# A change to a kernel

A Trainium2 kernel in raw Bass. Each change is traced through the code before it is run; then its result is given, and at the end why.

## The inputs

From the reference program:

~~~python
D_MODEL = 1024
BATCH = 1
SEQ = 512
DEPTH = 1
CTX_LEN = 256
GRID_W = 64
EPS = 1e-6
CHUNK = 128
A_GROUPS = 8
A_WIDTH = 1024
A_GROUP_DIM = A_WIDTH // A_GROUPS
N_HEADS = 16
N_KV_HEADS = 4
HEAD_DIM = 64
B_WIDTH = N_HEADS * HEAD_DIM
KV_WIDTH = N_KV_HEADS * HEAD_DIM
WINDOW = 128
BLOCK = 128
ROPE_BASE = 10000.0
N_EXPERTS = 16
CAPACITY_FACTOR = 2
D_EXPERT = 2048
OFF_U = 0
OFF_VA = OFF_U + A_WIDTH
OFF_Q = OFF_VA + A_WIDTH
OFF_K = OFF_Q + B_WIDTH
OFF_VB = OFF_K + KV_WIDTH
OFF_GATE = OFF_VB + KV_WIDTH
IN_COLS = OFF_GATE + 2 * D_MODEL
N_META = 16
N_DIR = 2
RWKV_HEADS = 8
RWKV_WIDTH = RWKV_HEADS * HEAD_DIM
DECAY_LORA = 64
ICL_LORA = 64
GATE_LORA = 160
LNX_EPS = 64e-5
ATTN_Q_HEADS = 8
ATTN_KV_HEADS = 2
ATTN_GROUP = ATTN_Q_HEADS // ATTN_KV_HEADS
ATTN_Q_WIDTH = ATTN_Q_HEADS * HEAD_DIM
ATTN_KV_WIDTH = ATTN_KV_HEADS * HEAD_DIM
Q_BLOCK = 128
ROPE_THETA = 10000.0
AXIS_DIM = HEAD_DIM // 2
AXIS_FREQS = AXIS_DIM // 2
D_FF = 4 * D_MODEL
NORM_EPS = 1e-6
def setup_inputs(seed=0):
    out = dict(first_inputs(seed))
    for name, value in second_inputs(seed + 1).items():
        if name != "x":
            out[name + "_2"] = value
    for name, value in third_inputs(seed + 2).items():
        if name != "x":
            out[name + "_3"] = value
    return out
def setup_inputs(seed=0):
    import zlib
    import numpy as np
    out = dict(_drawn_inputs(seed))
    spreads = {}
    factors = {'norm1_g': 2.829,
     'b_merge_gate': 8.0,
     'gmlp_ln_g': 4.497,
     'gmlp_ln_b': 8.0,
     'b_spatial': 8.0,
     'attn_sink': 64.0,
     'norm2_g': 3.139,
     'k_norm_g_2': 2.892,
     'pre_norm_3': 8.0,
     'post_norm_3': 8.0,
     'even_conv_b_3': 64.0,
     'ret_gn_3': 200.0,
     'q_a_norm_3': 8.0,
     'kv_a_norm_3': 8.0}
    for name, (base, spread) in spreads.items():
        noise = np.random.default_rng([zlib.crc32(name.encode()), seed]).standard_normal(out[name].shape)
        drawn = base * np.exp(spread * noise) if base else spread * noise
        out[name] = __import__('jax').numpy.asarray(drawn.astype(out[name].dtype))
    for name, factor in factors.items():
        out[name] = (out[name] * factor).astype(out[name].dtype)
    return out
~~~

## The kernel

This version passes the check below. Parts that the changes do not touch are left out, as marked.

~~~python
from contextlib import ExitStack, contextmanager
import numpy as np
import concourse.bass as bass
from concourse import mybir
ALU = mybir.AluOpType
ACT = mybir.ActivationFunctionType
AX = mybir.AxisListType
F32 = mybir.dt.float32
I32 = mybir.dt.int32
P = 128
D = 1024
KC = D // P
SEQ = 512
# ... lines 14 to 54 left out
    before = np.where(a[None] >= a[:, None], 0, neg)
    after = np.where(a[None] <= a[:, None], 0, neg)
# ... lines 57 to 60 left out
    before = [p < f, p > f]
# ... lines 62 to 106 left out
class Chain:
    def __init__(self, engine, count):
        self.engine, self.count = engine, count
    def __call__(self, ins):
        ins.then_inc(self.count.sem, self.count.add(1))
        self.engine.wait_ge(self.count.sem, self.count.at(self.count.sent))
class Core:
# ... lines 114 to 118 left out
        self.slabs = sb("slabs", [P, 7 * self.slab_cols])
# ... lines 120 to 126 left out
        self.small = sb("small", [P, 64])
        self.work = sb("work", [P, 2300])
        self.psum = ctx.enter_context(nc.psum_tensor("banks", [P, BANKS * 512], F32))
# ... lines 130 to 174 left out
    def col(self, name, i, rows=slice(0, P)):
        at = self.pcols[name] + i
        return self.param[rows, at:at + 1]
    def use_params(self, which, at=0):
        first = at
# ... lines 180 to 209 left out
        self.slot, self.turn, self.before, last, turns = [], [], [], {}, [0] * slots
# ... lines 211 to 245 left out
class DenseStage:
    def __init__(self, core, jobs, banks=range(BANKS), before=(), lanes=(), loads=(), pool_too=False):
        self.pool_too, self.later = pool_too, 0
        self.core, self.banks, self.before, self.lanes, self.loads = core, list(banks), before, lanes, loads
        self.ready = {}
        self.emptied = {"act": core.read_act, "dve": core.read_dve}
        self.work, self.units, self.first = [], [], {}
# ... lines 253 to 272 left out
    def after(self, name, i, other, j, by=1):
# ... lines 274 to 279 left out
        core = self.core
# ... lines 281 to 305 left out
        core = self.core
# ... lines 307 to 320 left out
    def woven(self, name, engine, main):
# ... lines 322 to 325 left out
        lanes = [(skip + later, (step for side in sides for step in side.steps(name, engine))) for skip, sides in self.lanes]
# ... lines 327 to 333 left out
    def run(self):
        core = self.core
        with core.stage() as block:
            @block.tensor
            def _(pe):
                self.woven("pe", pe, self.tensor(pe))
            @block.sync
            def _(sp):
                for dst, src in self.loads:
                    sp.dma_start(dst, src).then_inc(core.loaded.sem, core.loaded.add(16))
                core.done = self.last_tile + 1
                core.issue_weights(sp, core.done)
                if self.transfers:
                    self.transfers(sp)
                if self.loads:
                    sp.wait_ge(core.loaded.sem, core.loaded.at(16 * len(self.loads)))
            @block.scalar
            def _(act):
                self.woven("act", act, self.evictions("act", act))
            @block.vector
            def _(dve):
                self.woven("dve", dve, self.evictions("dve", dve))
            if self.pool_too:
                @block.gpsimd
                def _(pool):
                    self.woven("pool", pool, self.units)
# ... lines 360 to 402 left out
class Norm(Side):
    def __init__(self, core, sems, x, kc, tokens, squares, out, gain, n, eps=1e-6, shift=None, square=None, post=None, banks=(0, 2, 6),
                 keep=None, root_at=32):
        self.parted = False
        self.core, self.s, self.x, self.kc, self.tokens, self.squares, self.out = core, core.side[sems], x, kc, tokens, squares, out
# ... lines 408 to 425 left out
    def pe_sums(self, pe):
        core, s, mm, tokens = self.core, self.s, self.core.nc.tensor.matmul, self.tokens
# ... lines 428 to 438 left out
        pe.wait_ge(s["kept"].sem, s["kept"].at(1))
        for i, (t0, m) in enumerate(token_tiles(tokens)):
# ... lines 441 to 444 left out
        core, s, mm, tokens = self.core, self.s, self.core.nc.tensor.matmul, self.tokens
        if not self.parted:
            pe.wait_ge(s["inverse"].sem, s["inverse"].at(1))
        for i, (t0, m) in enumerate(token_tiles(tokens)):
# ... lines 449 to 452 left out
    def act_sums(self, act):
        core, s, nc, tokens = self.core, self.s, self.core.nc, self.tokens
# ... lines 455 to 460 left out
        nc.scalar.copy(self.keep[rows], self.part[rows]).then_inc(s["kept"].sem, s["kept"].add(1))
# ... lines 462 to 464 left out
        ins = root(core, self.root[:, 0:full], self.sums[:, 0:full], self.n, self.eps)
# ... lines 466 to 480 left out
        core, s, nc, tokens = self.core, self.s, self.core.nc, self.tokens
# ... lines 482 to 489 left out
        ins = nc.vector.reciprocal(self.root[:, 0:full], self.root[:, 0:full])
# ... lines 491 to 503 left out
                self.post(k).then_inc(s["step"].sem, s["step"].add(1))
# ... lines 505 to 544 left out
class TwoNorms(Side):
    def __init__(self, core, sems, x, squares, gain_squared, gain, out, keeps, root, meta=None):
        self.core, self.s, self.x, self.squares, self.gain_squared, self.gain, self.out = core, core.side[sems], x, squares, gain_squared, gain, out
        self.keeps, self.meta = keeps, meta
        self.part, self.sums, self.second = core.bank[0:2], core.bank[2], core.bank[3]
        self.first, self.both, self.spread_meta = core.bank[5], core.bank[7], core.bank[6][:, SEQ - META:SEQ]
# ... lines 551 to 553 left out
    def pe(self, pe):
        core, s, mm = self.core, self.s, self.core.nc.tensor.matmul
# ... lines 556 to 567 left out
        for i, kept in enumerate(("kept", "shifted")):
            pe.wait_ge(s[kept].sem, s[kept].at(1))
# ... lines 570 to 580 left out
    def act(self, act):
        core, s, nc = self.core, self.s, self.core.nc
        act.wait_ge(s["summed"].sem, s["summed"].at(1))
        nc.scalar.copy(self.keeps[0], self.part[0]).then_inc(s["kept"].sem, s["kept"].add(1))
# ... lines 585 to 593 left out
        step = Chain(dve, s["step"])
# ... lines 595 to 630 left out
        self.core, self.s, self.x, self.gain, self.out = core, core.side[sems], x, gain, out
# ... lines 632 to 636 left out
        core, s, mm, ident = self.core, self.s, self.core.nc.tensor.matmul, self.core.c("common", "ident")
# ... lines 638 to 649 left out
class HeadNorm(Side):
    def __init__(self, core, sems, x, chunks, tokens, squares, keep, sel, pick, per, n, eps, gain, out, banks, root, first=None,
                 after=None, scale=None, floor=None):
        self.after, self.scale, self.floor = after, scale, floor
        self.core, self.s, self.x, self.chunks, self.tokens, self.squares, self.keep = core, core.side[sems], x, chunks, tokens, squares, keep
# ... lines 655 to 658 left out
        self.first = first
        tiles = token_tiles(tokens)
        self.col = lambda t, c: (t * chunks + c) * per
    def pe(self, pe):
        core, s, mm, tokens, per = self.core, self.s, self.core.nc.tensor.matmul, self.tokens, self.per
        for i, cs in enumerate(self.groups):
            if i:
                pe.wait_ge(s["kept"].sem, s["kept"].at(i))
# ... lines 667 to 673 left out
            pe.wait_ge(s["kept"].sem, s["kept"].at(i + 1))
# ... lines 675 to 695 left out
    def act(self, act):
        core, s, nc, tokens = self.core, self.s, self.core.nc, self.tokens
        for i, cs in enumerate(self.groups):
# ... lines 699 to 706 left out
            nc.scalar.copy(self.keep[rows], self.part[rows]).then_inc(s["kept"].sem, s["kept"].add(1))
# ... lines 708 to 711 left out
        ins = root(core, self.root[:, 0:self.col(full, 0)], self.sums[:, 0:self.col(full, 0)], self.n, self.eps)
# ... lines 713 to 719 left out
        core, s, nc, tokens = self.core, self.s, self.core.nc, self.tokens
# ... lines 721 to 731 left out
            ins.then_inc(s["step"].sem, s["step"].add(1))
            dve.wait_ge(s["step"].sem, s["step"].at(1))
# ... lines 734 to 747 left out
        self.core, self.s, self.x, self.chunks, self.tokens, self.sel, self.n = core, core.side[sems], x, chunks, tokens, sel, n
        self.sums = [core.psum[:, 512 * b:512 * b + tokens] for b in banks]
    def pe(self, pe):
        core, s = self.core, self.s
# ... lines 752 to 770 left out
    def __init__(self, core, sems, x, chunks, tokens, rot, cos, sin, banks, tmp, first=None):
        self.core, self.s, self.x, self.chunks, self.tokens = core, core.side[sems], x, chunks, tokens
        self.rot, self.cos, self.sin, self.first, self.running = rot, cos, sin, first, {}
# ... lines 774 to 776 left out
        core, s = self.core, self.s
# ... lines 778 to 790 left out
        core, s, nc = self.core, self.s, self.core.nc
        step = Chain(dve, s["step"])
# ... lines 793 to 819 left out
        self.core, self.s, self.x, self.out, self.chunks, self.tokens, self.first = core, core.side[sems], x, out, chunks, tokens, first
        self.swapped = [core.psum[:, 512 * b:512 * b + tokens] for b in banks]
    def pe(self, pe):
        core, s = self.core, self.s
# ... lines 824 to 855 left out
    return core.nc.scalar.activation(out, sums, ACT.Sqrt, scale=1.0 / n, bias=core.eps[eps][0:out.shape[0]])
# ... lines 857 to 870 left out
def attention(core, pairs, scale, rows, probs, dv, base=0, gate=None, rest=None):
# ... lines 872 to 877 left out
        core.att[k] for k in ("s_ready", "s_read", "m_ready", "e_ready", "n_ready", "t_ready", "t_read", "o_ready", "o_read"))
    score = [core.psum[:, 1024 * h:1024 * (h + 1)] for h in range(2)]
    turned, result = core.psum[:, 4 * 512:7 * 512], core.bank[7]
    TAIL, R = 1024, 1280
# ... lines 882 to 1039 left out
        self.core, self.rows, self.bank, self.at, self.evicted, self.slots = core, rows, bank, at, evicted, slots
    def pe(self, pe):
        core, mm = self.core, self.core.nc.tensor.matmul
# ... lines 1043 to 1059 left out
        self.core, self.va, self.u, self.ws, self.bsB, self.mixed, self.consts, self.sums, self.square = core, va, u, ws, bsB, mixed, consts, sums, square
        self.banks, self.u_ready, self.va_ready = [core.bank[b] for b in banks], u_ready, va_ready
        self.mean, self.var = core.small[:, 24:28], core.small[:, 28:32]
    def pe(self, pe):
        core, m, mm = self.core, self.core.mix, self.core.nc.tensor.matmul
# ... lines 1065 to 1083 left out
        core, m, nc = self.core, self.core.mix, self.core.nc
# ... lines 1085 to 1104 left out
        core, m, nc = self.core, self.core.mix, self.core.nc
        step = Chain(dve, m["step"])
# ... lines 1107 to 1145 left out
class ModulationRows:
    def __init__(self, core, name, silu, kept, i):
        self.core, self.silu, self.kept, self.i = core, silu, kept, i
# ... lines 1149 to 1167 left out
    def act(self, act):
# ... lines 1169 to 1172 left out
        core.nc.scalar.copy(self.kept(self.i), self.bank).then_inc(core.seven["ada"].sem, core.seven["ada"].add(1))
# ... lines 1174 to 1198 left out
def first_block(core):
    nc, dram = core.nc, core.dram
    X, H, S2, S3, S4, S5, S6 = [s[:, :].rearrange("p (k t) -> p k t", k=KC) for s in core.slab]
# ... lines 1202 to 1375 left out
    SevenStage(core, parts, banks=range(5), loads=[(ws, dram["w_spatial"]), (bsB, dram["b_spatial"].partition_broadcast(P))],
               lanes=[(0, [ada]), (0, [rope_k, Idle(1), swap_k, Idle(1), swap_c]), (12, [channel]),
# ... lines 1378 to 1473 left out
class Router(Side):
# ... lines 1475 to 1490 left out
    def pe(self, pe):
# ... lines 1492 to 1517 left out
        pe.wait_ge(s["kept"].sem, s["kept"].at(1))
# ... lines 1519 to 1521 left out
        pe.wait_ge(s["kept"].sem, s["kept"].at(2))
# ... lines 1523 to 1536 left out
    def act(self, act):
        core, nc, s = self.core, self.core.nc, self.s
        act.wait_ge(s["summed"].sem, s["summed"].at(1))
        nc.scalar.copy(self.partial, self.raw).then_inc(s["kept"].sem, s["kept"].add(1))
        act.wait_ge(s["summed"].sem, s["summed"].at(2))
        nc.scalar.copy(self.keep, self.part).then_inc(s["kept"].sem, s["kept"].add(1))
# ... lines 1543 to 1552 left out
    def dve(self, dve):
# ... lines 1554 to 1556 left out
        step = Chain(dve, core.dve_step)
# ... lines 1558 to 1579 left out
def experts(core, x, xtok, rank, aff, iota, gain, shift):
# ... lines 1581 to 1605 left out
    with core.stage() as block:
# ... lines 1607 to 1740 left out
        def _(dve):
# ... lines 1742 to 1777 left out
            def gains_of_second():
                step = Chain(dve, core.dve_step)
                mu, own = (lambda name: core.param[:, core.pcols[name]:core.pcols[name] + 16]), core.small[:, 0:16]
                eight = lambda name: core.param[:, core.pcols[name]:core.pcols[name] + 8]
                dve.wait_ge(core.loaded.sem, core.loaded.at(16 * len(ahead_of)))
                step(nc.vector.tensor_tensor(own, mu("mu0"), mu("mu1"), ALU.add))
                nc.vector.tensor_scalar(own, own, -1.0, 1.0, ALU.mult, ALU.add)
# ... lines 1785 to 1871 left out
def second_block(core):
    nc, dram = core.nc, core.dram
    X, H, S2, S3, S4, S5, S6 = [s.rearrange("p (k t) -> p k t", k=KC) for s in core.slab]
# ... lines 1875 to 1877 left out
    of_h = lambda kk: H[:, kk, :]
    small, gains = core.small, core.gains
    raw, z = [S2, S3], [S4, S5]
    own, shifted = small[:, 0:16], core.dve_step
    def shift(dve, ch, t0, t1):
        if t1 < T:
            return
        step = Chain(dve, shifted)
        rows = slice(0, P if ch < 15 else 32)
        p_, z_ = raw[ch // KC][rows, ch % KC, :], z[ch // KC][rows, ch % KC, :]
        step(nc.vector.tensor_scalar(z_, p_, own[rows, ch:ch + 1], None, ALU.mult))
        step(nc.vector.scalar_tensor_tensor(out=z_[:, 1:T], in0=p_[:, 0:T - 1], scalar=core.col("mu0", ch, rows),
                                            in1=z_[:, 1:T], op0=ALU.mult, op1=ALU.add))
        step(nc.vector.scalar_tensor_tensor(out=z_[:, 0:T - 1], in0=p_[:, 1:T], scalar=core.col("mu1", ch, rows),
                                            in1=z_[:, 0:T - 1], op0=ALU.mult, op1=ALU.add))
    keep_raw = lambda eng, ps, ch, t0, t1: nc.scalar.copy(raw[ch // KC][0:ps.shape[0], ch % KC, t0:t1], ps)
# ... lines 1894 to 1896 left out
    norms = TwoNorms(core, 0, X[:, :, META:], S6[:, :, 0:SEQ], gains[:, 0:8], gains[:, 8:16], H[:, :, META:],
                     [core.rstd[:, 0:SEQ], core.slab[4][:, 0:SEQ]], small[:, 32:48],
                     (X[:, :, 0:META], H[:, :, 0:META], meta_gain, core.work[:, 2 * RW:2 * RW + KC * META].rearrange("p (k t) -> p k t", k=KC)))
# ... lines 1900 to 1908 left out
    first = FirstNorm(norms, lambda k: core.col("final", k))
    unit_keys = HeadNorm(core, 2, S4[:, 4:8], 4, T, S6[:, 4:8], core.rstd[:, :], core.c("common", "halves32"), core.c("common", "pick8"), 2, 1, 0.0,
                         lambda c: gains[:, 16 + c:17 + c], S6[:, 4:8], (6, 5, 6), core.work[:, 2 * RW + 2 * WIDE:2 * RW + 2 * WIDE + 50],
                         first=lambda act, c: act.wait_ge(shifted.sem, shifted.at(3 * (5 + c))), scale=lambda c: core.col("k_k", c), floor=1e-12)
# ... lines 1913 to 1919 left out
    flat = lambda t: Carve(t[:, :, :].rearrange("p k c -> p (k c)"))
    of_keys, of_receptances, of_values, fourth = flat(slot_of("rwkv_k")), flat(slot_of("rwkv_r")), flat(slot_of("rwkv_v")), flat(core.ring[SLOTS - 1])
    c = Carve(core.slabs[:, core.slab_cols:4 * core.slab_cols])
    slots = [RwkvSlot({"AR": fourth, "H": fourth, "BK": of_keys, "Vp": of_keys, "PC": of_keys, "G": of_receptances, "Rhat": of_receptances}),
             RwkvSlot({n: c for n in ("AR", "BK", "G", "H", "Rhat", "Vp", "PC")})]
# ... lines 1925 to 1931 left out
    def factor_inputs(what, engine):
# ... lines 1933 to 1936 left out
        if what == "constants":
            k_a = core.param[:, core.pcols["k_a"]:core.pcols["k_a"] + 4]
            step = Chain(engine, core.rwkv["step"])
# ... lines 1940 to 1957 left out
    ahead_of_tiles.place_free = used_weights
    DenseStage(core, [("rwkv_gates", units_of(of_h, T, keep_raw, post=("dve", shift), first=12)),
# ... lines 1960 to 1962 left out
               banks=range(4), before=[norms], loads=loads, lanes=[(1, [first]), (10, [gates, unit_keys]), (16, [ahead_of_tiles])], pool_too=True).run()
# ... lines 1964 to 1974 left out
    def kv_groups(c0, cw):
        for a, b in halves:
            yield (P, b - a, lambda w, kc, kk, a=a, b=b: (w[:, kc, 0:P], H[:, kk, a:b]), "act",
                   lambda eng, ps, a=a, b=b: nc.scalar.copy(k[:, 0, a:b], ps))
        yield from token_groups(H, T, P, P, lambda eng, ps, t, c0: nc.vector.tensor_copy(v[0:ps.shape[0], t, :], ps), "dve")
    again = NormAgain(core, 0, X, small[:, 32:48], lambda k: core.col("mix_g", k), H)
    y, bonus = S4[:, 0:4], S5[:, 0:4]
    def gated_output(dve, c):
        step = Chain(dve, outputs.s["step"])
        step(nc.vector.scalar_tensor_tensor(out=y[:, c, :], in0=y[:, c, :], scalar=core.col("lnx_b", c), in1=bonus[:, c, :], op0=ALU.add, op1=ALU.add))
        step(nc.vector.tensor_tensor(ya[:, c, :], y[:, c, :], g[:, c, :], ALU.mult))
    centred = Centre(core, 2, y, 4, T, core.c("common", "head"), 64, (3, 6))
    outputs = HeadNorm(core, 3, y, 4, T, S5[:, 4:8], core.rstd[:, :], core.c("common", "halves32"), core.c("common", "pick8"), 2, 64, 64e-5,
                       lambda c: core.col("lnx_g", c), y, (3, 5, 6), small[:, 0:50],
                       first=lambda act, c: act.wait_ge(centred.s["chunk"].sem, centred.s["chunk"].at(c + 1)), after=gated_output)
    qk = S2[:, 0:5]
    normed = HeadNorm(core, 1, qk, 5, T, core.slab[3][:, 640:640 + 5 * T].rearrange("p (c t) -> p c t", c=5), core.rstd[:, :],
                      core.c("common", "halves32"), core.c("common", "pick8"), 2, 64, 1e-6, lambda c: core.col("qg" if c < 4 else "kg", 0), qk,
                      (3, 5, 6), small[:, 0:50])
# ... lines 1994 to 2003 left out
    DenseStage(core, [("q2", units_of(of_h, T, copy_to(core, q))), ("kv2", kv_groups)], banks=(0, 1, 2), before=[again],
               lanes=[(0, [centred, outputs])]).run()
    turned.first = lambda pe, c: pe.wait_ge(normed.s["chunk"].sem, normed.s["chunk"].at(5))
    free, pair_of = Carve(spare[:, :, :].rearrange("p k c -> p (k c)")), lambda t, c: t[:, c:c + 2, :]
    scratch = Carve(core.work[:, T:])
    input_sums = [*(free(2 * T) for _ in range(3)), core.slab[2][:, 6 * T:8 * T]]
    in_halves = lambda k, a, b: H[:, 4 * k:4 * k + 4, a:b]
    def gate(name, to, i, **how):
        at = lambda p: pair_of(to, 4 * i + 2 * p)
        return SevenProducts(core, f"{name}{i}", in_halves, T, input_sums, scratch, at,
                             lambda act, p: nc.scalar.activation(at(p), at(p), ACT.Sigmoid), **how)
    scratch = Carve(core.work[:, T:])
    gates = [gate("gb2", gb, 1)]
    for name, to, i in (("ga2", ga, 1), ("gb2", gb, 0), ("ga2", ga, 0)):
        scratch = Carve(core.work[:, T:])
        gates.append(gate(name, to, i, plain=False, sums_of=gates[0]))
    SevenStage(core, gates, banks=(0, 1, 2), lanes=[(2, [normed, turned, Idle(2), other])]).run()
# ... lines 2021 to 2036 left out
    def joined(eng, ps, ch, t0, t1):
        nc.vector.tensor_tensor(gb[:, ch, t0:t1], ps, gb[:, ch, t0:t1], ALU.mult).then_inc(core.dve_step.sem, core.dve_step.add(1))
        nc.vector.wait_ge(core.dve_step.sem, core.dve_step.at(core.dve_step.sent))
        return nc.vector.tensor_tensor(ga[:, ch, t0:t1], ga[:, ch, t0:t1], gb[:, ch, t0:t1], ALU.add)
    gated = lambda eng, ps, ch, t0, t1: nc.vector.tensor_tensor(ga[:, ch, t0:t1], ps, ga[:, ch, t0:t1], ALU.mult)
    DenseStage(core, [("pa2", units_of(lambda kk: ya[:, kk, :], T, gated, "dve")), ("pb2", units_of(lambda kk: yb[:, kk, :], T, joined, "dve"))]).run()
    raw = [pair_of(S2, 2 * i) for i in range(2)]
    added = lambda dve, p: nc.vector.tensor_tensor(pair_of(X, 2 * p), raw[p % 2], pair_of(X, 2 * p), ALU.add)
    SevenStage(core, [SevenProducts(core, "wo2", lambda k, a, b: ga[:, 4 * k:4 * k + 4, a:b], T, core.slab[5], Carve(core.slab[6]), lambda p: raw[p % 2],
                                    added, "dve", behind=lambda act, p: nc.scalar.activation(pair_of(S3, 2 * p), pair_of(X, 2 * p), ACT.Square))]).run()
# ... lines 2047 to 2057 left out
    normed = Norm(core, 0, X, KC, T, S3, H, lambda c: core.col("ffn_g", c), D)
    flat = Carve(spare[:, :, :].rearrange("p k c -> p (k c)"))
    normed_h = core.side[0]["chunk"]
    up = SevenProducts(core, "ff1", lambda k, a, b: H[:, 4 * k:4 * k + 4, a:b], T, core.slab[6], flat, lambda p: hidden[:, 2 * p:2 * p + 2, :],
                       relu_squared, ready=lambda dve: dve.wait_ge(normed_h.sem, normed_h.at(KC)))
    ring4 = spare[:, :, :].rearrange("p k c -> p (k c)")[:, 0:15 * T // 2].rearrange("p (k t) -> p k t", k=15)
    down = DeepProducts(core, "ff2", hidden, T, X, S6, H, ring4, core.rstd[:, 0:T // 2], Carve(core.work), up)
    SevenStage(core, [up, down], before=[normed], loads=loads, lanes=[(10, [Angles(core, 1, where, core.work[:, SEQ:2 * SEQ], len(loads))])]).run()
class SevenStage(DenseStage):
    def __init__(self, core, parts, before=(), lanes=(), loads=(), banks=range(BANKS), pool_too=False):
        self.core, self.parts, self.before, self.lanes, self.loads, self.pool_too = core, parts, before, lanes, loads, pool_too
        self.units = range(sum(4 * part.count for part in parts)) if pool_too else ()
        self.last_tile = parts[-1].last_tile
        self.transfers, self.later = None, 1
        uses, done = [], {}
        for part in parts:
            done = part.follow(done, uses, [core.bank[b] for b in banks])
    def tensor(self, pe):
        for i, part in enumerate(self.parts):
            yield from part.pe(pe, self.before if i == 0 else ())
    def evictions(self, which, engine):
        for part in self.parts:
            yield from part.act(engine) if which == "act" else part.dve(engine)
class SevenProducts:
    ORDER = (4, 1, 6, 7, 2, 5, 3)
    READ = {4: "held", 1: "copied", 6: "u2", 7: "u3", 2: "out11", 5: "out22", 3: "out12"}
    def __init__(self, core, name, x, tokens, sums, scratch, out, post=None, by="act", ready=None, x_ready=None, plain=True, behind=None, sums_of=None,
                 rows=False, scaled=None):
        self.core, self.name, self.out, self.post, self.by, self.plain = core, name, out, post, by, int(plain)
        self.behind, self.sums_of, self.rows, self.scaled = behind, sums_of, rows, scaled
        wide = 2 * P if rows else P
        self.next_sums, self.sums_made = None, False
        self.gate, self.late, self.hands_on, self.place_free = None, None, False, lambda engine, p: None
# ... lines 2091 to 2108 left out
        self.s1 = [self.of_bank(scratch(self.bank_cols)) for _ in range(2)]
        self.u2, self.u3 = (self.of_bank(scratch(self.bank_cols)) for _ in range(2))
# ... lines 2111 to 2123 left out
    def follow(self, done, uses, banks):
# ... lines 2125 to 2135 left out
        totals.update(product=7 * new - finals, sums=0 if self.sums_of else 1, plain=4 * self.plain, plain_read=4 * self.plain, rows=self.count if self.post else 0,
# ... lines 2137 to 2151 left out
    def pair_done(self, engine, p):
        if self.post:
            self.after(engine, "rows", p + 1)
        elif p < self.plain:
            self.after(engine, "plain_read", 4)
        else:
            self.after(engine, "out12", p - self.plain + 1)
# ... lines 2159 to 2173 left out
    def pe(self, pe, before):
# ... lines 2175 to 2196 left out
        for p in range(self.plain, self.count):
# ... lines 2198 to 2201 left out
            if nth == 1 and not self.sums_of:
# ... lines 2203 to 2224 left out
    def act(self, act):
# ... lines 2226 to 2234 left out
        for p in range(self.plain, self.count):
# ... lines 2236 to 2240 left out
            self.place_free(act, p)
# ... lines 2242 to 2271 left out
    def make_sums(self, dve):
        tt, step = self.core.nc.vector.tensor_tensor, Chain(dve, self.core.seven["step"])
# ... lines 2274 to 2282 left out
    def dve(self, dve):
        core, nc = self.core, self.core.nc
        tt = nc.vector.tensor_tensor
        if not self.sums_of and not self.sums_made:
# ... lines 2287 to 2293 left out
        for p in range(self.plain, self.count):
# ... lines 2295 to 2307 left out
            self.place_free(dve, p)
# ... lines 2309 to 2341 left out
class DeepProducts:
    def __init__(self, core, name, x, tokens, out, T3, T2, T4, T4_last, scratch, up):
# ... lines 2344 to 2352 left out
        self.s1, self.u2, self.u3 = (scratch(n) for _ in range(3))
# ... lines 2354 to 2412 left out
    def dve(self, dve):
        core, s, nc = self.core, self.core.deep, self.core.nc
        tt = nc.vector.tensor_tensor
        step = Chain(dve, s["step"])
# ... lines 2417 to 2442 left out
        for i, (q, t, tile, A) in enumerate(self.tiles):
            X = lambda a, b: self.out[:, 2 * q + a, self.halves[b][0]:self.halves[b][1]]
# ... lines 2445 to 2490 left out
class Carve:
    def __init__(self, region):
        self.region, self.at = region, 0
    def __call__(self, n):
        self.at += n
        assert self.at <= self.region.shape[1]
        return self.region[:, self.at - n:self.at]
# ... lines 2498 to 2500 left out
class RwkvStream:
    def __init__(self, core, i, square, early, late):
# ... lines 2503 to 2506 left out
        take = Carve(square)
# ... lines 2508 to 2511 left out
        take = Carve(early)
# ... lines 2513 to 2516 left out
class RwkvSlot:
    def __init__(self, homes):
        sizes = {"AR": 4 * WIDE, "BK": 4 * WIDE, "G": 2 * NBLK * 64, "H": 2 * NBLK * 64, "Rhat": 2 * WIDE, "Vp": WIDE, "PC": 2 * NBLK}
        m = {name: homes[name](size) for name, size in sizes.items()}
        self.AR, self.BK = (m[n].rearrange("p (d j t) -> p d j t", d=2, j=2) for n in ("AR", "BK"))
        self.G, self.Hs = (m[n].rearrange("p (d b c) -> p d b c", d=2, c=64) for n in ("G", "H"))
        self.Rhat, self.Vp = m["Rhat"].rearrange("p (d t) -> p d t", d=2), m["Vp"]
        self.PC = m["PC"].rearrange("p (d b) -> p d b", d=2)
class RwkvPiece:
# ... lines 2526 to 2530 left out
    def col(self, name):
        return self.core.col(name, self.m)
# ... lines 2533 to 2567 left out
class Factors(Side):
    def __init__(self, core, w, p, lora, wd_ad, icl, t1, t2, goes_on, bank):
        self.core, self.w, self.p, self.lora, self.wd_ad, self.icl, self.t1, self.t2, self.goes_on, self.bank = (
            core, w, p, lora, wd_ad, icl, t1, t2, goes_on, bank)
        self.one_less = core.small[:, 16:20]
# ... lines 2573 to 2575 left out
    def place_free(self, name, engine):
# ... lines 2577 to 2600 left out
    def act(self, act):
        core, w, p, nc, r = self.core, self.w, self.p, self.core.nc, self.core.rwkv
        T, icl = TOK2, self.icl
        mix = lambda d, to: nc.scalar.activation(to, icl[:, d, 0:T], ACT.Identity, bias=self.one_less[:, w.m:w.m + 1], scale=w.col("k_a"))
        self.place_free("act", act)
        for j, (dst, bias) in enumerate(((w.BK[:, :, 1], "w0"), (icl, "a0"))):
            for d in range(2):
                for s, (a, b) in enumerate(self.halves):
# ... lines 2609 to 2612 left out
                    nc.scalar.activation(dst[:, d, a:b], self.bank[:, 0:b - a], ACT.Sigmoid,
                                         bias=core.col(bias, 4 * d + w.m)).then_inc(r["gate_read"].sem, r["gate_read"].add(1))
# ... lines 2615 to 2622 left out
        ins = mix(1, self.t1)
# ... lines 2624 to 2637 left out
    def pool(self, pool):
        w, p, nc, r, T = self.w, self.p, self.core.nc, self.core.rwkv, TOK2
        self.place_free("pool", pool)
# ... lines 2641 to 2646 left out
    def dve(self, dve):
        core, w, p, nc, r, T = self.core, self.w, self.p, self.core.nc, self.core.rwkv, TOK2
        tt, icl, t1, t2, goes_on = nc.vector.tensor_tensor, self.icl, self.t1, self.t2, self.goes_on
        step = Chain(dve, r["step"])
# ... lines 2651 to 2655 left out
        self.place_free("dve", dve)
# ... lines 2657 to 2684 left out
        step(tt(t1, t1, w.k, ALU.mult))
# ... lines 2686 to 2688 left out
        step(tt(w.BK[:, 1, 1, 0:T], t1, w.BK[:, 1, 0, 0:T], ALU.mult))
# ... lines 2690 to 2693 left out
        step(tt(t2, t1, t2, ALU.add))
        nc.vector.scalar_tensor_tensor(out=t2, in0=t2, scalar=w.col("r_k"), in1=w.r, op0=ALU.mult,
# ... lines 2696 to 2703 left out
def recurrence(core, pieces, streams, factors, ahead):
# ... lines 2705 to 2738 left out
    def run(name, engine, tiles, scan):
        in_turn([*(tiles(st, plan.start[i], plan.jobs[i]) for i, st in enumerate(streams)),
                 in_rounds([(at, scan(p, w)) for p, (at, w) in enumerate(zip(scan_at, pieces))]),
                 in_rounds([(at, f.steps(name, engine)) for at, f in zip(pre_at, factors)])])
    for p, f in enumerate(factors):
        if p:
            f.place_free = lambda name, engine, p=p: tiles_done(engine, p - 1)
    with core.stage() as block:
# ... lines 2747 to 2752 left out
        def _(pe):
# ... lines 2754 to 2874 left out
            run("pe", pe, tiles, scan)
        @block.scalar
        def _(act):
# ... lines 2878 to 2921 left out
            run("act", act, tiles, scan)
        @block.gpsimd
        def _(pool):
# ... lines 2925 to 2953 left out
            run("pool", pool, tiles, scan)
        @block.vector
        def _(dve):
# ... lines 2957 to 2968 left out
            def tiles(st, start, jobs):
                yield from idle_until(0, start)
                for i, parts in enumerate(jobs):
# ... lines 2972 to 2976 left out
                    tile_step = Chain(dve, st.dve_step)
# ... lines 2978 to 3013 left out
            run("dve", dve, tiles, scan)
# ... lines 3015 to 3017 left out
def plan_third(core):
# ... lines 3019 to 3021 left out
    for name, n in (("qk3", 1024), ("v3", D), ("gret", D), ("cb", D), ("cc", D), ("cx", D), ("gconv", D)):
        core.third_cols[name] = (at, at + n)
        at += n
    for name in ("qk3", "cc", "v3", "cx", "gconv", "gret", "cb"):
# ... lines 3026 to 3046 left out
class Angles(Side):
# ... lines 3048 to 3060 left out
    def dve(self, dve):
        core, nc, ang, turns = self.core, self.core.nc, self.ang, self.where
        step = Chain(dve, self.s["step"])
# ... lines 3064 to 3076 left out
            step(nc.vector.scalar_tensor_tensor(out=to, in0=turns, scalar=-TURN[0], in1=ang, op0=ALU.mult, op1=ALU.add))
            yield
            for part in TURN[1:]:
                step(nc.vector.scalar_tensor_tensor(out=to, in0=turns, scalar=-part, in1=to, op0=ALU.mult, op1=ALU.add))
                yield
            if ahead:
                step(nc.vector.tensor_scalar(to, to, HALF_PI, None, ALU.add))
                yield
            nc.vector.tensor_scalar(to, to, 3.1415925, -3.1415925, ALU.min, ALU.max).then_inc(self.s["step"].sem, self.s["step"].add(1))
            yield
        dve.wait_ge(self.s["step"].sem, self.s["step"].at(self.s["step"].sent))
        nc.vector.tensor_tensor(core.gains[:, 0:8], eight("final2"), eight("final2"), ALU.mult)
        nc.vector.tensor_tensor(core.gains[:, 8:16], eight("final2"), eight("pre"), ALU.mult).then_inc(self.s["shifted"].sem, self.s["shifted"].add(1))
        yield
def third_block(core, out):
    nc, dram = core.nc, core.dram
    slabs = [s.rearrange("p (k t) -> p k t", k=KC) for s in core.slab]
    x = slabs[0][:, :, META:]
    H, S2, S3, S4, S5, S6 = [s[:, :, 0:SEQ] for s in slabs[1:]]
    spare = core.ring[SLOTS - 1][:, :, :]
    c = lambda name: core.c("third", name)
    sin, cos = core.work[:, 1276:1788], core.work[:, 1788:2300]
    qk, R = S2, S2
    v = core.slab[3][:, 0:4 * D].rearrange("p (t c) -> p t c", t=4)
    norms = TwoNorms(core, 0, x, slabs[6][:, :, META:], core.gains[:, 0:8], core.gains[:, 8:16], H, [core.rstd[:, 0:SEQ], core.work[:, 0:SEQ]],
                     core.small[:, 32:48])
    two = lambda t, p: t[:, 2 * p:2 * p + 2, :]
    in_halves = lambda t: lambda k, a, b: t[:, 4 * k:4 * k + 4, a:b]
# ... lines 3105 to 3126 stand in the diff
    normed_h = norms.s["chunk"]
    scratch = Carve(flat[5])
    qk3 = SevenProducts(core, "qk3", in_halves(H), SEQ, flat[4], scratch, lambda p: two(qk, p), ready=lambda dve: dve.wait_ge(normed_h.sem, normed_h.at(KC)))
    cc = SevenProducts(core, "cc", in_halves(H), SEQ, flat[4], scratch, lambda p: two(u, p), plain=False, sums_of=qk3)
    rotated.first = lambda pe, c: qk3.pair_done(pe, c // 2)
    SevenStage(core, [qk3, cc], banks=range(5), before=[norms],
               lanes=[(1, [FirstNorm(norms, lambda k: core.col("final2", k))]), (16, [rotated])]).run()
# ... lines 3134 to 3144 stand in the diff
        nc.vector.tensor_tensor(two(conv, p), two(conv, p), two(u, p), ALU.mult).then_inc(gated.sem, gated.add(1))
    def gate_retention(dve, p):
        dve.wait_ge(normed.s["chunk"].sem, normed.s["chunk"].at(2 * p + 2))
        nc.vector.tensor_tensor(two(R, p), two(R, p), two(u, p), ALU.mult).then_inc(gated.sem, gated.add(1))
    def times_conv(dve, p):
        dve.wait_ge(gated.sem, gated.at(p + 1))
        return nc.vector.tensor_tensor(two(conv, p), two(conv, p), two(u, p), ALU.mult)
# ... lines 3152 to 3165 stand in the diff
        return Norm(core, 0, y, KC, SEQ, squares, y, lambda k: core.col("post", KC * i + k), D,
                    post=lambda k: nc.vector.tensor_tensor(x[:, k, :], x[:, k, :], y[:, k, :], ALU.add))
    SevenStage(core, [SevenProducts(core, "wo3", lambda k, a, b: (R, conv)[k][:, :, a:b], SEQ, core.slabs[:, 5 * core.slab_cols:], Carve(flat[1]),
                                    lambda p: two(S4, p), square_of(S4, S3))]).run()
    first = added(S4, S3, 0)
    pre = Norm(core, 1, x, KC, SEQ, S3, H, lambda k: core.col("pre", KC + k), D, square="act")
    pre.x_ready = lambda act, k: act.wait_ge(first.s["step"].sem, first.s["step"].at(k + 1))
    cq, ckv, kr, gate = S2[:, 0:3], S2[:, 3:5], S2[:, 5:6], spare
    latents = [Norm(core, 2, cq, 3, SEQ, S6, cq, lambda k: core.col("qa", k), 384, square="act", banks=(4, 5, 6), root_at=37),
               Norm(core, 3, ckv, 2, SEQ, S6[:, 3:5], ckv, lambda k: core.col("kva", k), 256, square="act", banks=(4, 5, 6), root_at=37)]
    turn = Rope(core, 4, kr, 1, SEQ, core.c("common", "rot32"), cos, sin, (7,), core.work[:, 0:512])
    normed_h = core.side[1]["chunk"]
    scratch = Carve(flat[5])
    latent = SevenProducts(core, "latent", in_halves(H), SEQ, flat[4], scratch, lambda p: two(S2, p),
                           ready=lambda dve: dve.wait_ge(normed_h.sem, normed_h.at(KC)))
    gates = SevenProducts(core, "gate3", in_halves(H), SEQ, flat[4], scratch, lambda p: two(gate, p),
                          lambda act, p: nc.scalar.activation(two(gate, p), two(gate, p), ACT.Silu), plain=False, sums_of=latent)
    for side, c0 in ((latents[0], 0), (latents[1], 3)):
        side.x_ready = lambda act, k, c0=c0: latent.pair_done(act, (c0 + k) // 2)
    turn.first = lambda pe, k: latent.pair_done(pe, 2)
    SevenStage(core, [latent, gates], banks=range(4), before=[first, pre], lanes=[(13, [*latents, turn])]).run()
    qn, qr, kn = S3, S4, S5
    v = core.slab[6][:, 0:4 * D].rearrange("p (t c) -> p t c", t=4)
    def qb_groups(c0, cw):
        for h in range(2):
            yield (P, SEQ, lambda w, k, kk, at=P * h: (w[:, k, at:at + P], cq[:, kk, :]), "act",
                   lambda eng, ps, h=c0 // 192 + h: nc.scalar.copy(qn[:, h, :], ps))
# ... lines 3193 to 3201 left out
    stage = DenseStage(core, [("qb", qb_groups), ("kvb", kvb_groups)], banks=range(6), lanes=[(12, [turn])])
    turn.first = lambda pe, j: stage.wait_evicted(pe, "qb", 3 * j + 2)
    stage.run()
# ... lines 3205 to 3217 left out
    SevenStage(core, [SevenProducts(core, "wo4", in_halves(qn), SEQ, flat[4], Carve(flat[6]), lambda p: two(S5, p), square_of(S5, S2))]).run()
# ... lines 3219 to 3238 left out
class Retention(Side):
    def __init__(self, core, values_ready, q, k, v, R):
        self.core, self.values_ready, self.q, self.k, self.v, self.R = core, values_ready, q, k, v, R
# ... lines 3242 to 3249 left out
    def all_taken(self, engine, c):
# ... lines 3251 to 3292 left out
    def act(self, act):
        r, nc = self.core.ret, self.core.nc
        by4 = lambda t: t.rearrange("p (m i) -> p m i", m=4)
        for n in range(4):
# ... lines 3297 to 3299 left out
            for h in range(2):
                ins = nc.scalar.copy(self.R[:, h:8:2, n * P:(n + 1) * P], by4(self.values[h]))
# ... lines 3302 to 3400 left out
~~~

## The check

Each version is built for the chip and then run in the instruction-level simulator with its race detector on. The run must end, and the outputs must be finite and agree with the reference within bounds. A version can fail by a data race, a semaphore race, a deadlock, NaN or inf, wrong values, a read of memory that it has not written, or a refusal by the build. The simulator fills memory that was never written with NaN and refuses most reads of bytes that still belong to an earlier tile.

## Change 1, to the kernel above

~~~diff
--- before.py
+++ after.py
@@ -3105,22 +3105,15 @@
     flat = [t[:, :] for t in core.slab]
     u, conv = S6, spare
     conv_done, tap = core.dve_step, (lambda j, k: core.col("conv_w", j * KC + k))
-    def convolve(dve, k, t0, t1):
-        step = Chain(dve, conv_done)
-        step(nc.vector.tensor_scalar(conv[:, k, :], u[:, k, :], tap(2, k), core.col("conv_b", k), ALU.mult, ALU.add))
-        for j, back in ((1, 1), (0, 2)):
-            step(nc.vector.scalar_tensor_tensor(out=conv[:, k, back:], in0=u[:, k, 0:SEQ - back], scalar=tap(j, k), in1=conv[:, k, back:],
-                                                op0=ALU.mult, op1=ALU.add))
     def into_conv(dve, p):
         step = Chain(dve, conv_done)
         step(nc.vector.tensor_tensor(two(u, p), two(conv, p), two(u, p), ALU.mult))
         for k in (2 * p, 2 * p + 1):
-            if k < KC - 1:
-                step(nc.vector.tensor_scalar(conv[:, k, :], u[:, k, :], tap(2, k), core.col("conv_b", k), ALU.mult, ALU.add))
-                step(nc.vector.scalar_tensor_tensor(out=conv[:, k, 1:], in0=u[:, k, 0:SEQ - 1], scalar=tap(1, k), in1=conv[:, k, 1:],
-                                                    op0=ALU.mult, op1=ALU.add))
-                ins = nc.vector.scalar_tensor_tensor(out=conv[:, k, 2:], in0=u[:, k, 0:SEQ - 2], scalar=tap(0, k), in1=conv[:, k, 2:],
-                                                     op0=ALU.mult, op1=ALU.add)
+            step(nc.vector.tensor_scalar(conv[:, k, :], u[:, k, :], tap(2, k), core.col("conv_b", k), ALU.mult, ALU.add))
+            step(nc.vector.scalar_tensor_tensor(out=conv[:, k, 1:], in0=u[:, k, 0:SEQ - 1], scalar=tap(1, k), in1=conv[:, k, 1:],
+                                                op0=ALU.mult, op1=ALU.add))
+            ins = nc.vector.scalar_tensor_tensor(out=conv[:, k, 2:], in0=u[:, k, 0:SEQ - 2], scalar=tap(0, k), in1=conv[:, k, 2:],
+                                                 op0=ALU.mult, op1=ALU.add)
         return ins
     rotated = Rope(core, 2, qk, KC, SEQ, core.c("common", "rot32"), cos, sin, (6, 7), core.work[:, 0:512])
     kept = Retention(core, lambda pe: v3.pair_done(pe, 1), qk[:, 0:4], qk[:, 4:8], v, R)
@@ -3134,11 +3127,10 @@
     scratch = Carve(flat[5][:, 2 * SEQ:])
     v3 = SevenProducts(core, "v3", in_halves(H), SEQ, flat[4], scratch, lambda p: v[:, :, 4 * P * p:4 * P * (p + 1)], plain=False, sums_of=qk3, rows=True)
     cx = SevenProducts(core, "cx", in_halves(H), SEQ, flat[4], Carve(flat[5][:, 2 * SEQ:]), lambda p: two(conv, p), into_conv, "dve", plain=False, sums_of=qk3)
-    SevenStage(core, [v3, cx], banks=(0, 1, 2), lanes=[(6, [kept])]).run()
     normed = HeadNorm(core, 1, R, KC, SEQ, S3, flat[5][:, 0:SEQ], core.c("common", "ones")[:, 0:32], core.c("common", "pick4"), 1, P, 1e-6,
                       lambda k: core.col("gn", k), R, (3, 4, 5, 6), core.small[:, 0:32])
     gated = core.side[5]["step"]
-    scratch = Carve(flat[5][:, SEQ:])
+    scratch = Carve(flat[5][:, 4 * SEQ:])
     def silu(act, p):
         return nc.scalar.activation(two(u, p), two(u, p), ACT.Silu)
     def gate_conv(dve, p):
@@ -3152,14 +3144,14 @@
     own = lambda p: two(u, p)
     gconv = SevenProducts(core, "gconv", in_halves(H), SEQ, flat[4], scratch, own, silu, plain=False, sums_of=qk3)
     gret = SevenProducts(core, "gret", in_halves(H), SEQ, flat[4], scratch, own, silu, plain=False, sums_of=qk3)
-    cb = SevenProducts(core, "cb", in_halves(H), SEQ, flat[4], Carve(flat[5][:, SEQ:]), own, times_conv, "dve", plain=False, sums_of=qk3)
-    gconv.place_free = lambda engine, p: convolve(engine, KC - 1, 0, SEQ) if engine is nc.vector and p == 0 else None
+    cb = SevenProducts(core, "cb", in_halves(H), SEQ, flat[4], Carve(flat[5][:, 2 * SEQ:]), own, times_conv, "dve", plain=False, sums_of=qk3)
+    gconv.place_free = lambda engine, p: cx.pair_done(engine, p)
     gconv.gate_with(gate_conv)
     gret.gate_with(gate_retention, gconv)
     cb.gate_with(None, gret)
     for i, part in enumerate((gret, cb)):
         part.place_free = lambda engine, p, i=i: engine.wait_ge(gated.sem, gated.at(4 * i + p + 1))
-    SevenStage(core, [gconv, gret, cb], banks=(0, 1, 2, 7), lanes=[(2, [normed])]).run()
+    SevenStage(core, [v3, cx, gconv, gret, cb], banks=(0, 1, 2), lanes=[(6, [kept, normed])]).run()
     def square_of(y, squares):
         return lambda act, p: nc.scalar.activation(two(squares, p), two(y, p), ACT.Square)
     def added(y, squares, i):
~~~

### Trace

1. The diff, hunk by hunk.
 - Hunk 1 removes `convolve` and the `if k < KC - 1` test, so `into_conv` now convolves all eight chunks of `conv` (spare ring slot) from `u` (slab 6), counting on `core.dve_step`.
 - Hunk 2 drops the stage `[v3, cx]` with its lane `kept`, and moves the gconv/gret scratch from `flat[5][:, SEQ:]` to `flat[5][:, 4 * SEQ:]`.
 - Hunk 3 moves the cb scratch to `2 * SEQ`, replaces `gconv.place_free` by `cx.pair_done(engine, p)`, and runs one stage `[v3, cx, gconv, gret, cb]` on banks 0, 1, 2 with lane `(6, [kept, normed])`.

2. `into_conv`, p = 0: step u[0:2] = conv*u. For k = 0, tensor_scalar is stepped, tap 1 is stepped, and tap 0 is the unstepped `ins`. For k = 1 the same, with its tap 0 returned. The unstepped tap 0 of k = 0 writes conv[:, 0], which k = 1 does not touch. The returned instruction follows it on the same in-order Vector queue, and the steps of k = 1 also wait on later Vector work. For p = 3, k = 6 and k = 7 are both done, and the returned `ins` is that of k = 7. Before, chunk 7 was left to `convolve`. Each chunk is convolved exactly once, with operands of unchanged form, so the values agree with the removed lines.

3. Does gconv overwrite `u` too early? Its output is `own`, two(u, p), and cx's post both reads and writes two(u, p). The new `place_free` calls `cx.pair_done(engine, p)`. cx has a post, so this is `self.after(engine, "rows", p + 1)`. At p = 0 it waits for row count 1, at p = 3 for 4. It is called on the act side (`self.place_free(act, p)`) and on the dve side (`self.place_free(dve, p)`). The same wait on dve orders `gate_conv`, which reads conv(p) after the taps wrote it. That access closes on the "rows" count, given that the left-out increment sits on the returned instruction.

4. gret and cb on `u`: gret waits `gated` at 0 + p + 1, so 1..4, and cb waits at 4 + p + 1, so 5..8. `gate_conv` adds four and `gate_retention` adds four. `times_conv` waits `gated.at(p + 1)`, which is met by then. None of these numbers moved.

5. Scratch columns. A slab is 8 * 528 = 4224 columns, as slab views `(k t)` and META 16 give. From 4 * SEQ = 2048 there remain 2176 columns, shared by gconv and gret through one Carve. The printed takes are two s1, u2 and u3, four of `bank_cols`. A quarter of a pair of [P, 512] outputs is 256 columns, so a part takes 1024 and both take 2048, which fits. Any further take in lines 2091 to 2108 is not visible. cx and cb lie at 1024..2048; v3, with 512-column products, covers 1024..3072. Reuse across parts rests on `follow(done, uses, ...)`, whose body is left out.

6. Is 0..512 of flat[5] free for the keep of `normed`? No SevenProducts scratch goes below 1024. The Retention homes are left out. The keep copy follows Retention's copies on the Scalar queue, and those follow PE's last results.

7. PSUM: the main products hold banks 0 to 2, and `normed` holds 3 to 6. Retention's bank lines are left out. PE of `normed` writes its sums after squares made by ACT, whose increments come after ACT's retention evictions in a strict FIFO queue, so an ACT read of a bank is over by then. Giving up bank 7 costs only depth.

8. Squares go to S3, which is slab 3, and `v` is slab 3 as well. Could a square overwrite `v` while PE still reads it? ACT copies the results of n = 3 only after PE's last value products, and the squares stand after those copies on ACT. PE matmuls complete in program order. This closes as far as Retention's last v reads feed the last results.

9. Who orders `normed` behind `kept` on R? Previously `kept` ran in one stage and `normed` in the next, with the stage end between them. Now both are in one lane, in sequence on each engine. Retention.act, for n = 0..3 and h = 0, 1, does `ins = nc.scalar.copy(self.R[:, h:8:2, n * P:(n + 1) * P], ...)`. The last trip writes R[:, 0::2, 384:512] and then R[:, 1::2, 384:512]. HeadNorm.act next squares `self.x` chunk by chunk, and x is R. Chunk 0 over 512 tokens reads what the h = 0 copy wrote one instruction back, and chunk 1 what h = 1 wrote.

10. What wait stands between? HeadNorm takes `first`, called on act per chunk. Elsewhere in one lane it is given: `outputs` has `first=lambda act, c: act.wait_ge(centred.s["chunk"].sem, ...)`. `normed` is built here without `first`, and nothing assigns `normed.first` in the printed lines. The Trainium skill, on the Vector engine, says the pipeline flush does not make a same-engine read-after-write safe, and it reports the stale read for a ScalarE accumulator result used by the next op too. Issue order on ACT therefore does not close this pair. The main eviction steps woven between wait on product semaphores, not on the semaphore of the R copy. The tails of Retention.act (after the copy) and of HeadNorm.act (699 to 706) are left out; a self wait there would close it, but none is printed, and the old stage end made none necessary.

11. Deadlock: `gate_retention` on dve waits for `normed` chunk 2p + 2, and those increments come from the same dve queue. The lane starts at 6 and must finish `kept` and enough of `normed` before gret's gates. v3, cx and gconv come before gret, ten pairs of products. That is long, and the exact lane length is not printed. Step 7's bank claim also holds for reads by dve only if they precede ACT's last results, as the dependency of results on masked scores implies.

12. Weighing: the convolution, the u reuse and the carving close on printed lines. The removed stage end also removed the only visible order between the retention copies into R and the squares of `normed`. That is a read after a write on ACT with no semaphore, present on every schedule unless an unseen wait covers it. Next in rank are the lane-length deadlock and cross-part scratch reuse, both only possible. The forecast is a data race on R.

Verdict before the run: it fails with a data race (chance of passing: 42 in 100).

### Result

The version failed with a data race.

~~~text
RaceCondition: Single-core race (core 0)
READ(slabs) without proper synchronization with prior op WRITE(slabs) which is Activation instruction #1087, but this READ is only synchronized with Activation instructions through #1084.
Prior Instruction I-22966 : ACT TensorCopy wait:S[retention_values_full]>=4 out=[dt.float32@slabs_set+8832:[[29568, 128], [1056, 4], [1, 128]]] in=[dt.float32@banks_set+3072:[[4096, 128], [1, 512]]] 
Current Instruction I-22968 : ACT Activation out=[dt.float32@slabs_set+12672:[[29568, 128], [1, 512]]] in=[dt.float32@slabs_set+8448:[[29568, 128], [1, 512]], 0, 1, 0] func=ActivationFunctionType.Square  update:S[side1_squared]++1
~~~

## Trying a fix

Steps 9 and 10 found it. I-22966 (#1087) is the h = 0, n = 3 copy into `R`, at 8448 + 384 = 8832; I-22968 squares chunk 0 from 8448, synchronized only through #1084. `normed.first` must supply an ACT completion wait after both copies.

~~~diff
--- before.py
+++ after.py
@@ -3130,4 +3130,8 @@
     normed = HeadNorm(core, 1, R, KC, SEQ, S3, flat[5][:, 0:SEQ], core.c("common", "ones")[:, 0:32], core.c("common", "pick4"), 1, P, 1e-6,
                       lambda k: core.col("gn", k), R, (3, 4, 5, 6), core.small[:, 0:32])
+    def after_retention(act, c):
+        if c == 0:
+            Chain(act, core.side[3]["kept"])(nc.scalar.copy(S3[:, 0, 0:1], core.col("gn", 0)))
+    normed.first = after_retention
     gated = core.side[5]["step"]
     scratch = Carve(flat[5][:, 4 * SEQ:])
~~~

The small copy follows both retention copies on ACT's FIFO queue, and its awaited completion covers them before chunk 0 is squared. It writes a column that this square overwrites, so it takes no new space. Side 3 has no printed user in this stage. The remaining risks are a hidden race on `v`, the `keep` region or a PSUM bank, and the lane-length deadlock; these weigh more than the added count. Chance of passing: 66 in 100.

The patched version passed the check.

The run confirms that ordering the squares behind both copies removes the reported race, and the check found no second fault; the patched version was not run on a chip. That `first` is called before each square rests on left-out lines 699 to 706. The patch cures the fault by real order, at the price of one extra copy and a Scalar queue that waits between `kept` and `normed`. A wait at the end of `Retention.act` would be another place.

## Why change 1 failed

The rule is that queue order on one engine does not order a read behind an earlier write: a completion increment at or after the write has to be waited for, or an explicit drain or a stage end has to stand between them. Before the change `kept` ran in an earlier stage than `normed`, and the stage end kept them apart. For a chip it is unclear: the Trainium skill's Vector engine page reports stale same-engine reads, a ScalarE accumulator output among them, but says one intervening DVE op removes the Vector case; here the h = 1 copy intervenes. Not run.

The trace in hindsight. The forecast was right, and steps 9 and 10 decided it. Step 9 is false in "what the h = 0 copy wrote one instruction back": the h = 1 copy stands between, so the read comes two instructions later. Step 10's doubt about an unseen self wait is settled: none covers #1087. Steps 2 to 4 rest partly on left-out increments, step 5 on unseen takes and on `follow`, step 7 on unprinted Retention banks, step 10 on a guess about the woven eviction waits. Step 11's possible deadlock and a fault from the scratch reuse did not appear in the run of the patched version, which keeps those lines.

To carry over. When two lane parts from separate stages are merged into one, list each buffer that both touch and at least one writes, on the same engine or across engines, and each PSUM bank that both touch, reads against reads included, and look for what replaces the stage end. For a read after a write, that has to be a semaphore wait, also on one engine, where an explicit drain serves too.
